# A change to a kernel

A Trainium2 kernel in raw Bass. Each change is traced through the code before it is run; then its result is given, and at the end why.

## The inputs

From the reference program:

~~~python
D_MODEL = 1024
BATCH = 1
SEQ = 256
DEPTH = 1
CHUNK = 64
CONV_W = D_MODEL // 2
CONV_K = 3
N_HEADS = 8
HEAD_DIM = 64
ATT_W = N_HEADS * HEAD_DIM
IDX_HEADS = 4
IDX_DIM = 64
IDX_TOPK = 256
IDX_SCALE = (IDX_HEADS * IDX_DIM) ** -0.5
SPLIT_SIZES = (CONV_W, CONV_W, CONV_W,
               ATT_W, ATT_W, ATT_W,
               IDX_HEADS * IDX_DIM, IDX_DIM, IDX_HEADS,
               D_MODEL, D_MODEL)
IN_W = sum(SPLIT_SIZES)
N_EXPERTS = 32
TOP_K = 4
D_FF = D_MODEL
SWIGLU_LIMIT = 7.0
SWIGLU_ALPHA = 1.702
EXPERT_BLOCK = 256
EPS = 1e-6
kernel_name = 'hybrid_conv_dsa_moe_adaln_block'
_drawn_inputs = setup_inputs
def setup_inputs(seed: int = 0) -> dict:
    key = jax.random.key(seed)
    ks = jax.random.split(key, 20)
    f32 = jnp.float32
    def dense(k, shape, fan_in):
        return jax.random.normal(k, shape, f32) * fan_in ** -0.5
    def gain(k, shape):
        return 1.0 + 0.1 * jax.random.normal(k, shape, f32)
    def bias(k, shape, s):
        return s * jax.random.normal(k, shape, f32)
    L = DEPTH
    return {
        'x': jax.random.normal(ks[0], (BATCH, SEQ, D_MODEL), f32),
        'c': jax.random.normal(ks[1], (BATCH, D_MODEL), f32),
        'w_ada': dense(ks[2], (L, D_MODEL, 6 * D_MODEL), D_MODEL),
        'b_ada': bias(ks[3], (L, 6 * D_MODEL), 0.02),
        'norm1_g': gain(ks[4], (L, D_MODEL)),
        'w_in': dense(ks[5], (L, D_MODEL, IN_W), D_MODEL),
        'conv_w': dense(ks[6], (L, CONV_K, CONV_W), CONV_K),
        'q_norm_g': gain(ks[7], (L, HEAD_DIM)),
        'k_norm_g': gain(ks[8], (L, HEAD_DIM)),
        'w_conv_out': dense(ks[9], (L, CONV_W, D_MODEL), CONV_W),
        'w_attn_out': dense(ks[10], (L, ATT_W, D_MODEL), ATT_W),
        'w_o': dense(ks[11], (L, D_MODEL, D_MODEL), D_MODEL),
        'norm2_g': gain(ks[12], (L, D_MODEL)),
        'w_router': dense(ks[13], (L, D_MODEL, N_EXPERTS), D_MODEL),
        'b_router': bias(ks[14], (L, N_EXPERTS), 0.01),
        'w_gate_up': dense(ks[15], (L, N_EXPERTS, D_MODEL, 2 * D_FF), D_MODEL),
        'b_gate_up': bias(ks[16], (L, N_EXPERTS, 2 * D_FF), 0.02),
        'w_down': dense(ks[17], (L, N_EXPERTS, D_FF, D_MODEL), D_FF),
        'b_down': bias(ks[18], (L, N_EXPERTS, D_MODEL), 0.02),
    }
def setup_inputs(seed=0):
    import zlib
    import numpy as np
    out = dict(_drawn_inputs(seed))
    spreads = {}
    factors = {'q_norm_g': 3.949, 'k_norm_g': 4.021, 'b_router': 3.2, 'b_gate_up': 8.0, 'b_down': 8.0}
    for name, (base, spread) in spreads.items():
        noise = np.random.default_rng([zlib.crc32(name.encode()), seed]).standard_normal(out[name].shape)
        drawn = base * np.exp(spread * noise) if base else spread * noise
        out[name] = __import__('jax').numpy.asarray(drawn.astype(out[name].dtype))
    for name, factor in factors.items():
        out[name] = (out[name] * factor).astype(out[name].dtype)
    return out
~~~

## The kernel

This version passes the check below. Parts that the changes do not touch are left out, as marked.

~~~python
from contextlib import ExitStack
import concourse.bass as bass
from concourse import mybir
F32 = mybir.dt.float32
BF16 = mybir.dt.bfloat16
I32 = mybir.dt.int32
U32 = mybir.dt.uint32
ALU = mybir.AluOpType
ACT = mybir.ActivationFunctionType
AX_X = mybir.AxisListType.X
P = 128
D = 1024
T = 256
NT = T // P
KC = D // P
CONV = 512
HEADS = 8
HD = 64
# ... lines 19 to 22 left out
EXPERTS = 32
ROUTE = 4
# ... lines 25 to 28 left out
EPS = 1e-6
# ... lines 30 to 32 left out
BANK = 512
# ... lines 34 to 48 left out
JOBS = (["qi", "kiwi", "q0", "q1", "k0", "k1", "v0", "v1", "xin0", "xin1", "gc0", "gc1", "mod4", "mod5", "gb0", "gb1",
         "mod6", "mod7", "ga0", "ga1", "ga2", "ga3", "mod8", "mod9", "gB0", "gB1", "gB2", "gB3", "mod10", "mod11"]
        + [f"pa{n}" for n in range(4)] + [f"pb{n}" for n in range(4)] + [f"wo{n}" for n in range(4)])
JOB = {name: i for i, name in enumerate(JOBS)}
UNITS = 2 * 4
FIRST_UNIT_JOB = JOB["xin0"]
def hybrid_block(nc, x, c, w_ada, b_ada, norm1_g, w_in, conv_w, q_norm_g, k_norm_g, w_conv_out, w_attn_out, w_o,
                 norm2_g, w_router, b_router, w_gate_up, b_gate_up, w_down, b_down, out):
    with ExitStack() as ctx:
        def sb(name, shape, dt=F32):
            return ctx.enter_context(nc.sbuf_tensor(name, shape, dt))
        def sem(name):
            return ctx.enter_context(nc.semaphore(name))
        ps = ctx.enter_context(nc.psum_tensor("ps", [P, 8, BANK], F32))
        ring = sb("ring", [P, RING, SLOT])
        xs = sb("xs", [P, NT, D])
        modacc = sb("modacc", [P, 2, D])
        featT = sb("featT", [P, 2048])
        work = sb("work", [P, 4096])
        g1_row = sb("g1_row", [P, D])
        a2_row = sb("a2_row", [P, D])
        sh2_row = sb("sh2_row", [P, D])
        g2_row = sb("g2_row", [P, D])
        prod = sb("prod", [P, BANK])
        iota = sb("iota", [P, T])
        ident = sb("ident", [P, P])
# ... lines 75 to 80 stand in the diff
        br = sb("br", [1, EXPERTS])
        vec = sb("vec", [P, 64])
        rank = sb("rank", [P, NT, EXPERTS])
        gate = sb("gate", [P, NT, EXPERTS])
        counts = sb("counts", [1, EXPERTS], I32)
# ... lines 86 to 91 left out
        v_tok = ov[:, 6144:7168].rearrange("p (i n) -> p i n", i=NT)
        yA = ov[:, 4096:5120].rearrange("p (c t) -> p c t", t=T)
        qT = ov[:, 7168:8192].rearrange("p (c t) -> p c t", t=T)
        kT = ov[:, 8192:9216].rearrange("p (c t) -> p c t", t=T)
        qiT = ov[:, 9216:9728].rearrange("p (c t) -> p c t", t=T)
        kiT = ov[:, 9728:9984]
        gains = ov[:, 9984:10112].rearrange("p (a d) -> p a d", a=2)
# ... lines 99 to 107 stand in the diff
        am = work[:, 1536:2048].rearrange("p (i s) -> p i s", i=NT)
        sq = work[:, 2048:2560]
        lg = work[:, 2048:3072].rearrange("p (b h s) -> p b h s", b=2, h=2)
        pT = work[:, 3072:4096].rearrange("p (b h s t) -> p b h s t", b=2, h=2, s=2)
        h2 = work[:, 0:2048].rearrange("p (i n) -> p i n", i=NT)
        bd = work[0:EXPERTS, 2048:3072]
        bias3 = work[0:96, 3072:4096].bitcast(BF16)
        bias_raw = modacc[0:96, :, :].rearrange("p i n -> p (i n)")
        part = [modacc[:, 0, :].bitcast(BF16).rearrange("p (i n) -> p i n", i=NT),
                modacc[:, 1, :].bitcast(BF16).rearrange("p (i n) -> p i n", i=NT),
                g1_row[:, :].bitcast(BF16).rearrange("p (i n) -> p i n", i=NT)]
        gT = prod[0:EXPERTS, 0:T]
# ... lines 120 to 133 left out
        silu_c = vec[:, 0:8]
# ... lines 135 to 138 left out
        ms = vec[:, 40:42]
        rstd = vec[:, 42:44]
# ... lines 141 to 143 left out
        hs = sb("hs", [P, 32])
        rt = sb("rt", [P, 64])
        lr = sb("lr", [P, NT, EXPERTS])
        idx8 = sb("idx8", [P, NT, 8], U32)
        m_b = sb("m_b", [P, NT, EXPERTS], BF16)
        hit = work[:, 0:256].rearrange("p (i k e) -> p i k e", i=NT, k=ROUTE)
        hit_g = work[:, 256:512].rearrange("p (i k e) -> p i k e", i=NT, k=ROUTE)
        mask = work[:, 512:576].rearrange("p (i e) -> p i e", i=NT)
        landed = [sem(f"landed{s}") for s in range(RING)]
        w_used = sem("w_used")
        ada_steps = sem("ada_steps")
        x_in = sem("x_in")
# ... lines 156 to 163 stand in the diff
        consts = sem("consts")
        dve_step = sem("dve_step")
# ... lines 166 to 175 left out
        mod_summed = sem("mod_summed")
# ... lines 177 to 179 left out
        job_done = sem("job_done")
# ... lines 181 to 201 left out
        x1_ready = sem("x1_ready")
        sumsq2 = sem("sumsq2")
        ms2_done = sem("ms2_done")
        std2_done = sem("std2_done")
        h2_ready = sem("h2_ready")
        h2_T = sem("h2_T")
        h2T_dve = sem("h2T_dve")
        h2T_act = sem("h2T_act")
        part0 = sem("part0")
        rest0 = sem("rest0")
        part1 = sem("part1")
        parts_ready = sem("parts_ready")
        router_done = sem("router_done")
        top_ready = sem("top_ready")
        top_exp = sem("top_exp")
        mask_b_ready = sem("mask_b_ready")
        gates_ready = sem("gates_ready")
        rank_done = sem("rank_done")
        gate_T = sem("gate_T")
        gT_ready = sem("gT_ready")
# ... lines 222 to 238 left out
        main_sems = (onehot_ready, sg_ready, gathered, xg_ready, gu_done, glu_ready, lin_ready, prod_ready,
# ... lines 240 to 247 left out
        GLU, LIN, AUX, YB = 4, 5, 6, 7
        MORE_PASSES = range(1, T // SLOTS)
        def slot(item):
            return ring[:, ITEM[item] % FRONT_RING, :]
# ... lines 252 to 254 left out
        def turns(eng, body):
            body(0, 0)
            with eng.Fori(0, (EXPERTS - 2) // 3) as group:
                for j in range(3):
                    body(1 + j, group)
            body(EXPERTS - 1, 0)
# ... lines 261 to 266 stand in the diff
                    if was[0] == "ada":
                        sp.wait_ge(ada_steps, KC * (was[1] + 1))
                    else:
                        sp.wait_ge(w_used, PE_ITEMS.index(was) + 1)
# ... lines 271 to 286 left out
            def load_expert(first, group):
# ... lines 288 to 306 left out
                if first == 0:
                    sp.wait_ge(merged, 4)
            turns(sp, load_expert)
            for i in range(NT):
                sp.wait_ge(fin_ready, i + 1)
                sp.dma_start(out[0, i * P:(i + 1) * P, :], xs[:, i, :]).then_inc(out_done, 16)
            sp.wait_ge(out_done, 16 * NT)
        @block.gpsimd
        def _(pool):
            pool.memset(ident[:], 0.0).then_inc(consts, 1)
# ... lines 317 to 325 stand in the diff
                               pattern=[[1, P]], channel_multiplier=-1).then_inc(consts, 1)
# ... lines 327 to 339 stand in the diff
            pool.wait_ge(gu_bias_in, 48)
            pool.wait_ge(pv_done, UNITS)
            n = 0
            for r in range(3):
                rs = slice(32 * r, 32 * r + 32)
                for step in range(r + 1):
                    if step:
                        pool.tensor_tensor(bias_raw[rs, :], bias_raw[rs, :], bias3[rs, :], ALU.subtract)\
                            .then_inc(bias_steps, 1)
                        n += 1
                        pool.wait_ge(bias_steps, n)
# ... lines 351 to 356 stand in the diff
            def step(ins):
# ... lines 358 to 372 stand in the diff
            for i in range(NT):
                act.activation(featT[:, 0:D], xs[:, i, :], ACT.Square, accum_out=ms[:, i:i + 1]).then_inc(sumsq1, 1)
                act.wait_ge(sumsq1, i + 1)
            act.wait_ge(ms1_done, 1)
            act.activation(rstd[:, :], ms[:, :], ACT.Sqrt).then_inc(std1_done, 1)
            act.wait_ge(xT_done, 1)
            act.wait_ge(mod1_ready, 1)
# ... lines 380 to 385 stand in the diff
                act.activation(dst, ps[:, 4 + j % 2, :], func, scale=scale).then_inc(bank_read[j % 2], 1)
            def fold(ap):
                return ap.rearrange("p c t -> p (c t)")
            job_copy("qi", fold(qiT))
            j = JOB["kiwi"]
            act.wait_ge(job_done, j + 1)
            step(act.activation(kiT, ps[:, 5, 0:T], ACT.Copy))
            act.activation(vec[:, 32:40], ps[:, 5, T:T + 8], ACT.Copy, scale=IDX_SCALE).then_inc(bank_read[1], 1)
# ... lines 394 to 400 left out
                                   ACT.Relu).then_inc(relu_done, 1)
            for i in range(NT):
# ... lines 403 to 412 stand in the diff
                               ACT.Copy).then_inc(qkT_ready, 1)
            def softmax_exp(u):
                i, w = u // 4, P * (u // 4 + 1)
                act.wait_ge(max_ready, u + 1)
                for h in range(2):
                    act.activation(lg[:, u % 2, h, 0:w], lg[:, u % 2, h, 0:w], ACT.Exp, bias=neg_max[:, u % 2, h:h + 1],
                                   accum_out=row_sum[:, u % 2, h:h + 1]).then_inc(exp_done, 1)
# ... lines 420 to 432 left out
            for name in JOBS[FIRST_UNIT_JOB:JOB["pa0"]]:
# ... lines 434 to 451 left out
                    probs_T_copy(k // 2)
                if k % 2 == 0 and k // 2 < UNITS:
# ... lines 454 to 474 stand in the diff
                               bias=rt[:, 24 + i:25 + i], accum_out=rt[:, 26 + i:27 + i]).then_inc(top_exp, 1)
            def evacuate_gather(sems, dst, v):
                act.wait_ge(sems[2], v)
                act.activation(dst, ps[:, AUX, :], ACT.Copy).then_inc(sems[3], 1)
# ... lines 479 to 488 left out
            def expert(first, group):
# ... lines 490 to 502 left out
                evacuate_transposes(main_sems, sgT, e + 1)
# ... lines 504 to 506 left out
        def _(dve):
            n_step = [0]
            def step(ins):
                n_step[0] += 1
# ... lines 511 to 524 stand in the diff
            dve.tensor_copy(small[:, 0:28], ps[:, 7, 0:28]).then_inc(rows_out, 1)
            dve.wait_ge(sig_c_done, 1)
            dve.wait_ge(rows_out, 1)
            dve.tensor_tensor(silu_c, small[:, 0:8], sig_c, ALU.mult).then_inc(silu_done, 1)
            dve.wait_ge(silu_done, 1)
            dve.wait_ge(sumsq1, 2)
            dve.tensor_scalar(ms[:, :], ms[:, :], 1.0 / D, EPS, ALU.mult, ALU.add).then_inc(ms1_done, 1)
# ... lines 532 to 546 left out
            for i in range(NT):
# ... lines 548 to 551 left out
                for h in range(1, IDX_HEADS):
                    ins = dve.scalar_tensor_tensor(out=s, in0=relu[:, h % 2, h // 2, 0:w], scalar=wi[:, i, h:h + 1],
# ... lines 554 to 613 left out
            for name in JOBS[FIRST_UNIT_JOB:JOB["pa0"]]:
                j = JOB[name]
                n = int(name[-1])
                bank = ps[:, 4 + j % 2, :]
# ... lines 618 to 649 left out
            for n in range(4):
# ... lines 651 to 654 left out
                dve.wait_ge(job_done, j + 1)
                dve.wait_ge(bank_read[jg % 2], jg // 2 + 1)
                dve.tensor_tensor(s, ps[:, 4 + j % 2, :], s, ALU.mult).then_inc(bank_read[j % 2], 1)
# ... lines 658 to 664 stand in the diff
                dve.wait_ge(job_done, j + 1)
                if n:
                    dve.wait_ge(x1_ready, n)
# ... lines 668 to 725 stand in the diff
                ins.then_inc(sems[0], 1)
            def build_scatter(sems, e, lo):
                for i in range(NT):
                    ins = dve.tensor_scalar(sg[:, i], iota[:, lo].unsqueeze(1).broadcast_to([P, 2, SLOTS]),
                                            rank[:, i, bass.ds(e, 1)], gate[:, i, bass.ds(e, 1)], ALU.is_equal, ALU.mult)
                ins.then_inc(sems[1], 1)
            def pick_expert(e):
                dve.tensor_copy(pick_e[0:96, :], pick[:, bass.ds(e, 1)].broadcast_to([96, SLOTS])).then_inc(pick_ready, 1)
            def swiglu(sems, v):
# ... lines 735 to 743 left out
                dve.tensor_tensor(act_v, lin, sig, ALU.mult).then_inc(sems[9], 1)
            def evacuate_y(sems, bank, dst, v):
                dve.wait_ge(sems[13], v)
# ... lines 747 to 755 stand in the diff
                e = dve.snap(first + 3 * group)
                count = dve.value_load(counts[0:1, bass.ds(e, 1)])
# ... lines 758 to 761 left out
                with dve.If(count > SLOTS):
                    with dve.Fori(1, T // SLOTS) as p:
                        with dve.If(count > p * SLOTS):
# ... lines 765 to 770 left out
                            evacuate_y(more_sems, AUX, y_o, v)
                            dve.reg_add(more, more, 1)
                buffers_free()
                if first < EXPERTS - 1:
                    build_onehot(main_sems, e + 1, first_places)
                build_scatter(main_sems, e, first_places)
                swiglu(main_sems, e + 1)
                if first < EXPERTS - 1:
                    pick_expert(e + 1)
                evacuate_y(main_sems, YB, y, e + 1)
            turns(dve, expert)
            dve.wait_ge(acc_done, 1)
            for i in range(NT):
                for half in range(2):
                    cols = slice(half * BANK, (half + 1) * BANK)
                    step(dve.tensor_tensor(prod[:], ps[:, 2 * i + half, :], g2_row[:, cols], ALU.mult))
                    ins = dve.tensor_tensor(xs[:, i, cols], xs[:, i, cols], prod[:], ALU.add)
# ... lines 788 to 792 left out
        def _(pe):
# ... lines 794 to 796 left out
            def feature_job(name, cols, item, src=hT, kc=KC, m=BANK):
# ... lines 798 to 801 left out
                for n, at in enumerate(cols):
                    for k in range(kc):
                        ins = pe.matmul(ps[:, 4 + j % 2, n * T:(n + 1) * T], w[:, k, at:at + P], src[:, k, :],
                                        start=(k == 0), stop=(k == kc - 1))
# ... lines 806 to 813 stand in the diff
                for i in range(NT):
                    ins = pe.transpose(ps[:, k // 2, (k % 2) * T + i * P:(k % 2) * T + (i + 1) * P],
                                       xn[:, i, k * P:(k + 1) * P], ident[:])
            ins.then_inc(xT_done, 1)
            pe.wait_ge(rows_out, 1)
# ... lines 819 to 826 stand in the diff
            used = [0]
            block_last = {"kiwi": ("in", "idx"), "q1": ("in", "q"), "k1": ("in", "k"), "v1": ("in", "v"),
# ... lines 829 to 837 left out
            def job(name):
                j = JOB[name]
                bank = ps[:, 4 + j % 2, :]
# ... lines 841 to 843 left out
                elif name == "kiwi":
# ... lines 845 to 850 left out
                    for i in range(NT):
                        for k in range(KC):
                            ins = pe.matmul(bank[:, T + 4 * i:T + 4 * i + 4], hT[:, k, i * P:(i + 1) * P],
                                            w[:, k, WI - QI:WI - QI + 4], start=(k == 0), stop=(k == KC - 1),
                                            skip_group_check=True)
# ... lines 856 to 868 left out
                    finish(feature_job(name, (2 * m * P, (2 * m + 1) * P), item=("in", f"{name[:-1]}{n // 2}")))
                elif name[:3] == "mod":
# ... lines 871 to 878 stand in the diff
                        pe.nop().then_inc(mod_summed, 1)
                elif name[:2] in ("pa", "pb"):
                    if name == "pa0":
                        pe.wait_ge(bank_read[0], JOB["gb0"] // 2 + 1)
                        pe.wait_ge(bank_read[1], JOB["gb1"] // 2 + 1)
# ... lines 884 to 887 left out
                else:
                    i, half = n // 2, n % 2
# ... lines 890 to 904 left out
            for i in range(NT):
                w = P * (i + 1)
                for h in range(IDX_HEADS):
                    half = slice(64 * (h % 2), 64 * (h % 2) + 64)
# ... lines 909 to 919 left out
            def logits(u):
# ... lines 921 to 926 left out
                for h in range(2):
                    half = slice(64 * h, 64 * h + 64)
# ... lines 929 to 941 left out
            def values(u):
# ... lines 943 to 946 left out
                if u == 0:
                    pe.wait_ge(bank_read[1], JOB["v1"] // 2 + 1)
                for h in range(2):
                    for s in range(n):
                        head = 2 * hp + h
                        ins = pe.matmul(ps[64 * h:64 * h + 64, 7, (u % 2) * P:(u % 2) * P + P],
# ... lines 953 to 959 stand in the diff
                    values(k // 2 - 1)
                if k % 2 == 1 and k // 2 < UNITS:
# ... lines 962 to 1001 stand in the diff
                    n = 0
                    for h in part:
                        for i in range(NT):
                            ins = pe.matmul(ps[:, AUX, k * SLOTS:(k + 1) * SLOTS], h[:, i, k * P:(k + 1) * P],
                                            onehot[:, i, :], start=(n == 0), stop=(n == 5))
                            n += 1
                ins.then_inc(sems[2], 1)
            def wait_sixth(first, group, q):
# ... lines 1010 to 1012 left out
            def gate_up(sems, src, first, group, main):
                for j in range(2):
                    for bank, at in ((GLU, 0), (LIN, FF)):
                        pe.matmul(ps[64 * j:64 * j + 64, bank, :], pick_e[0:96, :],
                                  bias3[:, at + j * BANK:at + (j + 1) * BANK], start=True, stop=False,
                                  skip_group_check=True)
# ... lines 1019 to 1049 left out
            def scatter(sems, src, rows_t, v, last=False):
                pe.wait_ge(sems[14], v)
                pe.wait_ge(sems[12], v)
                for i in range(NT):
                    for j in range(2):
# ... lines 1055 to 1065 stand in the diff
                e = pe.snap(first + 3 * group)
                count = pe.value_load(counts[0:1, bass.ds(e, 1)])
# ... lines 1068 to 1072 left out
                with pe.If(count > SLOTS):
                    with pe.Fori(1, T // SLOTS) as p:
                        with pe.If(count > p * SLOTS):
# ... lines 1076 to 1079 left out
                            gate_up(more_sems, xg_o, first, group, False)
                            turn_act(more_sems, v)
                            down(more_sems, AUX, first, group, False, v)
# ... lines 1083 to 1085 left out
                gate_up(main_sems, xg, first, group, True)
                if first < EXPERTS - 1:
# ... lines 1088 to 1093 stand in the diff
                pe.wait_ge(down_done, e + 1)
                pe.nop().then_inc(w_used, 1)
            turns(pe, expert)
            scatter(main_sems, y, sgT, EXPERTS, last=True).then_inc(acc_done, 1)
_INS = ['x', 'c', 'w_ada', 'b_ada', 'norm1_g', 'w_in', 'conv_w', 'q_norm_g', 'k_norm_g', 'w_conv_out', 'w_attn_out',
# ... lines 1099 to 1114 left out
~~~

## The check

Each version is built for the chip and then run in the instruction-level simulator with its race detector on. The run must end, and the outputs must be finite and agree with the reference within bounds. A version can fail by a data race, a semaphore race, a deadlock, NaN or inf, wrong values, a read of memory that it has not written, or a refusal by the build. The simulator fills memory that was never written with NaN and refuses most reads of bytes that still belong to an earlier tile.

## Change 1, to the kernel above

~~~diff
--- before.py
+++ after.py
@@ -75,6 +75,7 @@
         ones = sb("ones", [P, P])
         before = sb("before", [P, P], BF16)
         ones_b = sb("ones_b", [P, P], BF16)
+        zeros_b = sb("zeros_b", [1, P], BF16)
         pick = sb("pick", [96, EXPERTS])
         small = sb("small", [P, 32])
         wr = sb("wr", [P, KC, EXPERTS])
@@ -99,9 +100,10 @@
         xinS = ov[:, 10112:11136].rearrange("p (c t) -> p c t", t=T)
         conv_u = ov[:, 11136:12168].rearrange("p (c t) -> p c t", t=T + 2)
         rows = prod[0:28, 0:P]
+        ada_bias = prod[32:44, :]
         hT = featT[:, :].rearrange("p (c t) -> p c t", t=T)
         mT = hT
-        h2T = hT
+        h2T = featT[:, :].rearrange("p (i k t) -> p i k t", i=NT, k=KC)
         relu = work[:, 0:1024].rearrange("p (b h t) -> p b h t", b=2, h=2)
         yB = work[:, 0:1024].rearrange("p (c t) -> p c t", t=T)
         score = work[:, 1024:1536].rearrange("p (i s) -> p i s", i=NT)
@@ -156,8 +158,6 @@
         rows_in = sem("rows_in")
         small_in = sem("small_in")
         gains_in = sem("gains_in")
-        ada_bias_in = [sem(f"ada_bias_in{i}") for i in range(2)]
-        modacc_zero = sem("modacc_zero")
         down_bias_in = sem("down_bias_in")
         gu_bias_in = sem("gu_bias_in")
         bias_steps = sem("bias_steps")
@@ -261,6 +261,11 @@
         block = ctx.enter_context(nc.Block())
         @block.sync
         def _(sp):
+            sp.dma_start(rows[0:8, :], c.rearrange("b (k p) -> (b k) p", p=P)).then_inc(rows_in, 16)
+            sp.dma_start(rows[8:16, :], norm1_g.rearrange("b (k p) -> (b k) p", p=P)).then_inc(rows_in, 16)
+            sp.dma_start(rows[16:28, :], conv_w.rearrange("b j (k p) -> (b j k) p", p=P)).then_inc(rows_in, 16)
+            sp.dma_start(ada_bias, b_ada.rearrange("b (k n) -> (b k) n", n=BANK)).then_inc(rows_in, 16)
+            sp.dma_start(xs[:], x[0].rearrange("(i p) n -> p i n", p=P)).then_inc(x_in, 16)
             for i, (kind, n) in enumerate(STREAM):
                 if i >= FRONT_RING:
                     was = STREAM[i - FRONT_RING]
@@ -317,9 +322,10 @@
             pool.memset(ones[:], 1.0).then_inc(consts, 1)
             pool.memset(ones_b[:], 1.0).then_inc(consts, 1)
             pool.memset(pick[:], 0.0).then_inc(consts, 1)
+            pool.memset(zeros_b[:], 0.0).then_inc(consts, 1)
             pool.iota(iota[:], [[1, T]], base=0, channel_multiplier=0,
                       allow_small_or_imprecise_dtypes=True).then_inc(consts, 1)
-            pool.wait_ge(consts, 5)
+            pool.wait_ge(consts, 6)
             pool.affine_select(out=ident[:], in_=ident[:], compare_op=ALU.not_equal, fill=1.0, base=0,
                                pattern=[[-1, P]], channel_multiplier=1).then_inc(consts, 1)
             pool.affine_select(out=before[:], in_=ones_b[:], compare_op=ALU.is_gt, fill=0.0, base=0,
@@ -327,13 +333,7 @@
             for r in range(3):
                 pool.affine_select(out=pick[:], in_=pick[:], compare_op=ALU.not_equal, fill=1.0, base=-32 * r,
                                    pattern=[[-1, EXPERTS]], channel_multiplier=1).then_inc(consts, 1)
-                pool.wait_ge(consts, 8 + r)
-            for p in range(6):
-                if p >= 2:
-                    pool.wait_ge(mod_summed, p - 1)
-                pool.memset(modacc[:, p % 2, :], 0.0).then_inc(modacc_zero, 1)
-                pool.wait_ge(modacc_zero, p + 1)
-                pool.dma_start(modacc[0:1, p % 2, :], b_ada[0:1, p * D:(p + 1) * D]).then_inc(ada_bias_in[p % 2], 16)
+                pool.wait_ge(consts, 9 + r)
             pool.wait_ge(mod_summed, 6)
             for r in range(3):
                 pool.dma_start(bias_raw[32 * r:32 * r + 32, :], b_gate_up[0]).then_inc(gu_bias_in, 16)
@@ -351,6 +351,15 @@
                     pool.tensor_copy(bias3[rs, :], bias_raw[rs, :]).then_inc(bias_steps, 1)
                     n += 1
                     pool.wait_ge(bias_steps, n)
+            for i in range(NT):
+                pool.wait_ge(part0, i + 1)
+                pool.wait_ge(h2_T, i + 1)
+                pool.tensor_tensor(h2[:, i, :], h2[:, i, :], part[0][:, i, :], ALU.subtract).then_inc(rest0, 1)
+                pool.wait_ge(rest0, i + 1)
+                pool.wait_ge(part1, i + 1)
+                pool.wait_ge(x1_ready, 4)
+                pool.tensor_tensor(part[2][:, i, :], h2[:, i, :], part[1][:, i, :], ALU.subtract)\
+                    .then_inc(parts_ready, 1)
         @block.scalar
         def _(act):
             n_step = [0]
@@ -358,15 +367,6 @@
                 n_step[0] += 1
                 ins.then_inc(act_step, 1)
                 act.wait_ge(act_step, n_step[0])
-            act.dma_start(xs[:], x[0].rearrange("(i p) n -> p i n", p=P)).then_inc(x_in, 16)
-            act.dma_start(rows[0:8, :], c.rearrange("b (k p) -> (b k) p", p=P)).then_inc(rows_in, 16)
-            act.dma_start(rows[8:16, :], norm1_g.rearrange("b (k p) -> (b k) p", p=P)).then_inc(rows_in, 16)
-            act.dma_start(rows[16:28, :], conv_w.rearrange("b j (k p) -> (b j k) p", p=P)).then_inc(rows_in, 16)
-            act.dma_start(wr[:], w_router[0].rearrange("(k p) e -> p k e", p=P)).then_inc(small_in, 16)
-            act.dma_start(br[:], b_router[0:1, :]).then_inc(small_in, 16)
-            act.dma_start(a2_row[:], norm2_g[0:1, :].broadcast_to([P, D])).then_inc(small_in, 16)
-            act.dma_start(gains[:, 0, :], q_norm_g[0:1, :].broadcast_to([P, HD])).then_inc(gains_in, 16)
-            act.dma_start(gains[:, 1, :], k_norm_g[0:1, :].broadcast_to([P, HD])).then_inc(gains_in, 16)
             act.wait_ge(rows_out, 1)
             act.activation(sig_c, small[:, 0:8], ACT.Sigmoid).then_inc(sig_c_done, 1)
             act.wait_ge(x_in, 16)
@@ -380,6 +380,11 @@
             for k in range(4, KC):
                 act.activation(hT[:, k, :], ps[:, k // 2, (k % 2) * T:(k % 2 + 1) * T], ACT.Identity, bias=sh1[:, k:k + 1],
                                scale=a1[:, k:k + 1]).then_inc(hT_act, 1)
+            act.dma_start(wr[:], w_router[0].rearrange("(k p) e -> p k e", p=P)).then_inc(small_in, 16)
+            act.dma_start(br[:], b_router[0:1, :]).then_inc(small_in, 16)
+            act.dma_start(a2_row[:], norm2_g[0:1, :].broadcast_to([P, D])).then_inc(small_in, 16)
+            act.dma_start(gains[:, 0, :], q_norm_g[0:1, :].broadcast_to([P, HD])).then_inc(gains_in, 16)
+            act.dma_start(gains[:, 1, :], k_norm_g[0:1, :].broadcast_to([P, HD])).then_inc(gains_in, 16)
             def job_copy(name, dst, func=ACT.Copy, scale=1.0):
                 j = JOB[name]
                 act.wait_ge(job_done, j + 1)
@@ -403,10 +408,10 @@
                 job_copy(f"q{i}", q_tok[:, i, :])
             for i in range(NT):
                 job_copy(f"k{i}", k_tok[:, i, :])
-            for i in range(NT):
-                job_copy(f"v{i}", v_tok[:, i, :])
             act.wait_ge(head_ms, 1)
             act.activation(hs[:], hs[:], ACT.Sqrt).then_inc(head_std, 1)
+            for i in range(NT):
+                job_copy(f"v{i}", v_tok[:, i, :])
             for n, dst in enumerate((qT, qT, kT, kT)):
                 act.wait_ge(qk_T, n + 1)
                 act.activation(dst[:, :, (n % 2) * P:(n % 2) * P + P], ps[:, n, :].rearrange("p (c t) -> p c t", c=4),
@@ -454,21 +459,32 @@
                     softmax_exp(k // 2)
             act.wait_ge(pv_done, UNITS)
             act.dma_start(bd, b_down[0]).then_inc(down_bias_in, 16)
-            for i in range(NT):
+            def square_sum(i):
                 act.wait_ge(x1_ready, 2 * i + 2)
-                act.activation(ps[:, 6:8, :], xs[:, i, :].rearrange("p (b n) -> p b n", b=2), ACT.Square,
-                               accum_out=ms[:, i:i + 1]).then_inc(sumsq2, 1)
-                act.wait_ge(sumsq2, i + 1)
-            act.wait_ge(ms2_done, 1)
-            act.activation(rstd[:, :], ms[:, :], ACT.Sqrt).then_inc(std2_done, 1)
-            act.wait_ge(h2_ready, 2)
-            act.wait_ge(bias_steps, 9)
-            act.activation(part[0], h2, ACT.Copy).then_inc(part0, 1)
-            act.wait_ge(h2_T, 1)
-            for b in range(2, 4):
-                act.activation(fold(h2T[:, 2 * b:2 * b + 2, :]), ps[:, b, :], ACT.Copy).then_inc(h2T_act, 1)
-            act.wait_ge(rest0, 1)
-            act.activation(part[1], h2, ACT.Copy).then_inc(part1, 1)
+                act.activation(h2[:, i, :], xs[:, i, :], ACT.Square, accum_out=ms[:, i:i + 1]).then_inc(sumsq2, 1)
+            def root(i):
+                act.wait_ge(ms2_done, i + 1)
+                act.activation(rstd[:, i:i + 1], ms[:, i:i + 1], ACT.Sqrt).then_inc(std2_done, 1)
+            def h2T_copy(i):
+                act.wait_ge(h2_T, i + 1)
+                act.wait_ge(job_done, len(JOBS))
+                act.activation(h2T[:, i, 4:8, :], ps[:, 2 * i + 1, :].rearrange("p (k t) -> p k t", k=4), ACT.Copy)\
+                   .then_inc(h2T_act, 1)
+            def split(i):
+                act.wait_ge(h2_ready, i + 1)
+                if i == 0:
+                    act.wait_ge(bias_steps, 9)
+                act.activation(part[0][:, i, :], h2[:, i, :], ACT.Copy).then_inc(part0, 1)
+                act.wait_ge(rest0, i + 1)
+                act.activation(part[1][:, i, :], h2[:, i, :], ACT.Copy).then_inc(part1, 1)
+            square_sum(0)
+            root(0)
+            split(0)
+            square_sum(1)
+            h2T_copy(0)
+            root(1)
+            h2T_copy(1)
+            split(1)
             for i in range(NT):
                 act.wait_ge(top_ready, i + 1)
                 act.activation(rt[:, 16 + 4 * i:20 + 4 * i], rt[:, 8 * i:8 * i + 4], ACT.Exp,
@@ -511,14 +527,19 @@
                 ins.then_inc(dve_step, 1)
                 dve.wait_ge(dve_step, n_step[0])
             def ada_pair(p):
-                dve.wait_ge(ada_bias_in[p % 2], 16 * (p // 2 + 1))
+                if p >= 2:
+                    dve.wait_ge(mod_summed, p - 1)
                 for b in (2 * p, 2 * p + 1):
                     wait_landed(dve, ("ada", b))
                     acc = modacc[:, p % 2, (b % 2) * BANK:(b % 2 + 1) * BANK]
                     for k in range(KC):
-                        dve.scalar_tensor_tensor(out=acc, in0=slot(("ada", b))[:, k * BANK:(k + 1) * BANK],
-                                                 scalar=silu_c[:, k:k + 1], in1=acc, op0=ALU.mult,
-                                                 op1=ALU.add).then_inc(ada_steps, 1)
+                        w = slot(("ada", b))[:, k * BANK:(k + 1) * BANK]
+                        if k == 0:
+                            ins = dve.tensor_scalar(acc, w, silu_c[:, 0:1], None, ALU.mult)
+                        else:
+                            ins = dve.scalar_tensor_tensor(out=acc, in0=w, scalar=silu_c[:, k:k + 1], in1=acc,
+                                                           op0=ALU.mult, op1=ALU.add)
+                        ins.then_inc(ada_steps, 1)
                         dve.wait_ge(ada_steps, KC * b + k + 1)
             dve.memset(conv_u[:, :, 0:2], 0.0)
             dve.wait_ge(rows_T, 1)
@@ -658,7 +679,7 @@
                 dve.wait_ge(bank_read[j % 2], j // 2 + 1)
                 dve.tensor_tensor(m, m, s, ALU.add).then_inc(merged, 1)
             dve.wait_ge(bank_read[1], JOB["mod5"] // 2 + 1)
-            for n in range(4):
+            def residual(n):
                 i, half = n // 2, n % 2
                 j = JOB[f"wo{n}"]
                 cols = slice(half * BANK, (half + 1) * BANK)
@@ -668,58 +689,50 @@
                 dve.tensor_tensor(prod[:], ps[:, 4 + j % 2, :], g1_row[:, cols], ALU.mult).then_inc(bank_read[j % 2], 1)
                 dve.wait_ge(bank_read[j % 2], j // 2 + 1)
                 dve.tensor_tensor(xs[:, i, cols], xs[:, i, cols], prod[:], ALU.add).then_inc(x1_ready, 1)
-            dve.wait_ge(sumsq2, 2)
-            dve.tensor_scalar(ms[:, :], ms[:, :], 1.0 / D, EPS, ALU.mult, ALU.add).then_inc(ms2_done, 1)
-            dve.wait_ge(std2_done, 1)
-            step(dve.reciprocal(rstd[:, :], rstd[:, :]))
-            for i in range(NT):
+            def norm2_ms(i):
+                dve.wait_ge(sumsq2, i + 1)
+                dve.tensor_scalar(ms[:, i:i + 1], ms[:, i:i + 1], 1.0 / D, EPS, ALU.mult, ALU.add).then_inc(ms2_done, 1)
+            def norm2_rows(i):
+                dve.wait_ge(std2_done, i + 1)
+                step(dve.reciprocal(rstd[:, i:i + 1], rstd[:, i:i + 1]))
                 step(dve.scalar_tensor_tensor(out=h2[:, i, :], in0=xs[:, i, :], scalar=rstd[:, i:i + 1], in1=a2_row[:],
                                               op0=ALU.mult, op1=ALU.mult))
                 dve.tensor_tensor(h2[:, i, :], h2[:, i, :], sh2_row[:], ALU.add).then_inc(h2_ready, 1)
-            dve.wait_ge(h2_T, 1)
-            for b in range(2):
-                dve.tensor_copy(h2T[:, 2 * b:2 * b + 2, :].rearrange("p c t -> p (c t)"), ps[:, b, :])\
+            def h2T_copy(i):
+                dve.wait_ge(h2_T, i + 1)
+                dve.wait_ge(job_done, len(JOBS))
+                dve.tensor_copy(h2T[:, i, 0:4, :], ps[:, 2 * i, :].rearrange("p (k t) -> p k t", k=4))\
                    .then_inc(h2T_dve, 1)
-            dve.wait_ge(part0, 1)
-            dve.wait_ge(h2_ready, 2)
-            dve.tensor_tensor(h2, h2, part[0], ALU.subtract).then_inc(rest0, 1)
-            dve.wait_ge(rest0, 1)
-            dve.wait_ge(part1, 1)
-            dve.tensor_tensor(part[2], h2, part[1], ALU.subtract).then_inc(parts_ready, 1)
-            dve.wait_ge(parts_ready, 1)
-            dve.wait_ge(consts, 10)
-            dve.wait_ge(router_done, 1)
-            step(dve.tensor_copy(lr[:], ps[:, AUX, 0:NT * EXPERTS].rearrange("p (i e) -> p i e", i=NT)))
-            for i in range(NT):
+            idxf = rt[:, 28:36].rearrange("p (i k) -> p i k", i=NT)
+            def route(i):
+                dve.wait_ge(router_done, i + 1)
+                step(dve.tensor_copy(lr[:, i, :], ps[:, AUX + i, 0:EXPERTS]))
                 step(dve.max(rt[:, 8 * i:8 * i + 8], lr[:, i, :]))
                 dve.tensor_scalar(rt[:, 24 + i:25 + i], rt[:, 8 * i:8 * i + 1], -1.0, None, ALU.mult)\
                    .then_inc(top_ready, 1)
                 step(dve.max_index(idx8[:, i, :], rt[:, 8 * i:8 * i + 8], lr[:, i, :]))
-            step(dve.tensor_copy(rt[:, 28:36].rearrange("p (i k) -> p i k", i=NT), idx8[:, :, 0:ROUTE]))
-            idxf = rt[:, 28:36].rearrange("p (i k) -> p i k", i=NT)
-            for i in range(NT):
+                step(dve.tensor_copy(idxf[:, i, :], idx8[:, i, 0:ROUTE]))
                 step(dve.tensor_tensor(hit[:, i], iota[:, 0:EXPERTS].unsqueeze(1).broadcast_to([P, ROUTE, EXPERTS]),
                                        idxf[:, i, :].unsqueeze(2).broadcast_to([P, ROUTE, EXPERTS]), ALU.is_equal))
                 step(dve.tensor_reduce(mask[:, i, :], hit[:, i].rearrange("p k e -> p e k"), AX_X, ALU.add))
-            dve.tensor_copy(m_b[:], mask).then_inc(mask_b_ready, 1)
-            dve.wait_ge(top_exp, 2)
-            step(dve.reciprocal(rt[:, 26:28], rt[:, 26:28]))
-            for i in range(NT):
-                step(dve.tensor_scalar(rt[:, 16 + 4 * i:20 + 4 * i], rt[:, 16 + 4 * i:20 + 4 * i], rt[:, 26 + i:27 + i],
-                                       None, ALU.mult))
-                step(dve.tensor_tensor(hit_g[:, i], hit[:, i],
-                                       rt[:, 16 + 4 * i:20 + 4 * i].unsqueeze(2).broadcast_to([P, ROUTE, EXPERTS]),
-                                       ALU.mult))
-                dve.tensor_reduce(gate[:, i, :], hit_g[:, i].rearrange("p k e -> p e k"), AX_X, ALU.add)\
-                   .then_inc(gates_ready, 1)
+                dve.tensor_copy(m_b[:, i, :], mask[:, i, :]).then_inc(mask_b_ready, 1)
+            dve.wait_ge(consts, 11)
+            residual(0)
+            residual(1)
+            norm2_ms(0)
+            norm2_rows(0)
+            residual(2)
+            residual(3)
+            h2T_copy(0)
+            norm2_ms(1)
+            norm2_rows(1)
+            route(0)
+            h2T_copy(1)
+            route(1)
             dve.wait_ge(rank_done, 1)
-            step(dve.scalar_tensor_tensor(out=rank[:], in0=ps[:, YB, 0:NT * EXPERTS].rearrange("p (i e) -> p i e", i=NT),
+            step(dve.scalar_tensor_tensor(out=rank[:], in0=ps[:, GLU, 0:NT * EXPERTS].rearrange("p (i e) -> p i e", i=NT),
                                           scalar=1.0, in1=mask, op0=ALU.add, op1=ALU.mult))
             step(dve.tensor_scalar(rank[:], rank[:], -1.0, None, ALU.add))
-            step(dve.tensor_copy(counts[:], ps[0:1, YB, NT * EXPERTS:(NT + 1) * EXPERTS]))
-            dve.wait_ge(gate_T, 1)
-            dve.tensor_copy(gT, ps[0:EXPERTS, AUX, 128:128 + T]).then_inc(gT_ready, 1)
-            dve.wait_ge(gates_ready, 2)
             def build_onehot(sems, e, lo):
                 for i in range(NT):
                     ins = dve.tensor_scalar(onehot[:, i, :], iota[:, lo], rank[:, i, bass.ds(e, 1)], None, ALU.is_equal)
@@ -747,9 +760,23 @@
                 dve.tensor_copy(dst, ps[:, bank, :]).then_inc(sems[14], 1)
             first_places = slice(0, SLOTS)
             build_onehot(main_sems, 0, first_places)
+            step(dve.tensor_copy(counts[:], ps[0:1, GLU, NT * EXPERTS:(NT + 1) * EXPERTS]))
             pick_expert(0)
             dve.wait_ge(pick_ready, 1)
             dve.nop().then_inc(routed, 1)
+            dve.wait_ge(top_exp, 2 * NT)
+            step(dve.reciprocal(rt[:, 26:28], rt[:, 26:28]))
+            for i in range(NT):
+                step(dve.tensor_scalar(rt[:, 16 + 4 * i:20 + 4 * i], rt[:, 16 + 4 * i:20 + 4 * i], rt[:, 26 + i:27 + i],
+                                       None, ALU.mult))
+                step(dve.tensor_tensor(hit_g[:, i], hit[:, i],
+                                       rt[:, 16 + 4 * i:20 + 4 * i].unsqueeze(2).broadcast_to([P, ROUTE, EXPERTS]),
+                                       ALU.mult))
+                dve.tensor_reduce(gate[:, i, :], hit_g[:, i].rearrange("p k e -> p e k"), AX_X, ALU.add)\
+                   .then_inc(gates_ready, 1)
+            dve.wait_ge(gate_T, 1)
+            dve.tensor_copy(gT, ps[0:EXPERTS, YB, 0:T]).then_inc(gT_ready, 1)
+            dve.wait_ge(gates_ready, 2)
             more = dve.alloc_register("dve_more")
             dve.reg_mov(more, 0)
             def expert(first, group):
@@ -806,8 +833,8 @@
                 return ins
             def finish(ins):
                 ins.then_inc(job_done, 1)
-            pe.wait_ge(consts, 6)
-            pe.wait_ge(rows_in, 48)
+            pe.wait_ge(consts, 7)
+            pe.wait_ge(rows_in, 64)
             pe.transpose(ps[:, 7, 0:28], rows, ident[0:28, 0:28]).then_inc(rows_T, 1)
             pe.wait_ge(xn_ready, 2)
             for k in range(KC):
@@ -819,8 +846,11 @@
             for p in range(2):
                 pe.wait_ge(ada_steps, 2 * KC * (p + 1))
                 for k in range(KC):
-                    ins = pe.matmul(ps[:, 7, 32 + 8 * p + k:33 + 8 * p + k], modacc[:, p, k * P:(k + 1) * P],
-                                    ones[:, 0:1], start=True, stop=True)
+                    o = ps[:, 7, 32 + 8 * p + k:33 + 8 * p + k]
+                    b = 2 * p + k // 4
+                    pe.matmul(o, modacc[:, p, k * P:(k + 1) * P], ones[:, 0:1], start=True, stop=False)
+                    ins = pe.matmul(o, ada_bias[:, (k % 4) * P:(k % 4 + 1) * P], ident[32:44, 32 + b:33 + b],
+                                    start=False, stop=True)
                 ins.then_inc(mod_summed, 1)
             pe.wait_ge(hT_dve, 4)
             pe.wait_ge(hT_act, 4)
@@ -871,8 +901,10 @@
                     b = int(name[3:])
                     wait_bank(j)
                     pe.wait_ge(ada_steps, KC * (b + 1))
-                    ins = pe.matmul(bank, ones[:], modacc[:, (b // 2) % 2, (b % 2) * BANK:(b % 2 + 1) * BANK],
-                                    start=True, stop=True)
+                    pe.matmul(bank, ones[:], modacc[:, (b // 2) % 2, (b % 2) * BANK:(b % 2 + 1) * BANK],
+                              start=True, stop=False)
+                    ins = pe.matmul(bank, ident[32:44, 32 + b:33 + b].broadcast_to([12, P]), ada_bias,
+                                    start=False, stop=True)
                     finish(ins)
                     if b % 2:
                         pe.wait_ge(job_done, j + 1)
@@ -953,7 +985,7 @@
                                         v_tok[:, s, head * HD:(head + 1) * HD], pT[:, u % 2, h, s, :],
                                         start=(s == 0), stop=(s == n - 1), skip_group_check=True)
                 ins.then_inc(pv_done, 1)
-            for name in JOBS[FIRST_UNIT_JOB:]:
+            for name in JOBS[FIRST_UNIT_JOB:JOB["wo3"]]:
                 job(name)
                 k = JOB[name] - FIRST_UNIT_JOB
                 if k >= 2 and k % 2 == 0 and k // 2 - 1 < UNITS:
@@ -962,40 +994,49 @@
                     probs_transpose(k // 2)
                 if k % 2 == 0 and k // 2 < UNITS:
                     logits(k // 2)
+            def turn_h2(i):
+                pe.wait_ge(h2_ready, i + 1)
+                for k in range(KC):
+                    ins = pe.transpose(ps[:, 2 * i + k // 4, (k % 4) * P:(k % 4 + 1) * P],
+                                       h2[:, i, k * P:(k + 1) * P], ident[:])
+                ins.then_inc(h2_T, 1)
+            def router(i):
+                pe.wait_ge(h2T_dve, i + 1)
+                pe.wait_ge(h2T_act, i + 1)
+                o = ps[:, AUX + i, 0:EXPERTS]
+                for k in range(KC):
+                    pe.matmul(o, h2T[:, i, k, :], wr[:, k, :], start=(k == 0), stop=False)
+                pe.matmul(o, ones[0:1, :], br[:], start=False, stop=True).then_inc(router_done, 1)
+            turn_h2(0)
+            job("wo3")
             pe.wait_ge(job_done, len(JOBS))
             pe.nop().then_inc(w_used, 2)
-            for i in range(NT):
-                pe.wait_ge(h2_ready, i + 1)
-                for k in range(KC):
-                    ins = pe.transpose(ps[:, k // 2, (k % 2) * T + i * P:(k % 2) * T + (i + 1) * P],
-                                       h2[:, i, k * P:(k + 1) * P], ident[:])
-            ins.then_inc(h2_T, 1)
-            pe.wait_ge(h2T_dve, 2)
-            pe.wait_ge(h2T_act, 2)
             pe.wait_ge(small_in, 48)
-            for i in range(NT):
-                o = ps[:, AUX, i * EXPERTS:(i + 1) * EXPERTS]
-                for k in range(KC):
-                    pe.matmul(o, h2T[:, k, i * P:(i + 1) * P], wr[:, k, :], start=(k == 0), stop=False)
-                ins = pe.matmul(o, ones[0:1, :], br[:], start=False, stop=True)
-            ins.then_inc(router_done, 1)
-            pe.wait_ge(consts, 10)
-            pe.wait_ge(mask_b_ready, 1)
-            pe.matmul(ps[:, YB, 0:32], before[:], m_b[:, 0, :], start=True, stop=True)
-            pe.matmul(ps[:, YB, 32:64], ones_b[:], m_b[:, 0, :], start=True, stop=False)
-            pe.matmul(ps[:, YB, 32:64], before[:], m_b[:, 1, :], start=False, stop=True)
-            pe.matmul(ps[:, YB, 64:96], ones_b[:], m_b[:, 0, :], start=True, stop=False)
-            pe.matmul(ps[:, YB, 64:96], ones_b[:], m_b[:, 1, :], start=False, stop=True).then_inc(rank_done, 1)
-            pe.wait_ge(gates_ready, 2)
-            for i in range(NT):
-                ins = pe.transpose(ps[0:EXPERTS, AUX, 128 + i * P:128 + (i + 1) * P], gate[:, i, :], ident[:])
-            ins.then_inc(gate_T, 1)
-            pe.wait_ge(gT_ready, 1)
-            pe.wait_ge(down_bias_in, 16)
+            router(0)
+            turn_h2(1)
+            router(1)
+            pe.wait_ge(consts, 11)
             for i in range(NT):
                 for half in range(2):
-                    pe.matmul(ps[:, 2 * i + half, :], gT[:, i * P:(i + 1) * P], bd[:, half * BANK:(half + 1) * BANK],
-                              start=True, stop=False, skip_group_check=True)
+                    pe.matmul(ps[:, 2 * i + half, :], zeros_b[:], ones_b[0:1, 0:1].broadcast_to([1, BANK]), start=True,
+                              stop=False, skip_group_check=True)
+            pe.wait_ge(mask_b_ready, 2)
+            pe.matmul(ps[:, GLU, 0:32], before[:], m_b[:, 0, :], start=True, stop=True)
+            pe.matmul(ps[:, GLU, 32:64], ones_b[:], m_b[:, 0, :], start=True, stop=False)
+            pe.matmul(ps[:, GLU, 32:64], before[:], m_b[:, 1, :], start=False, stop=True)
+            pe.matmul(ps[:, GLU, 64:96], ones_b[:], m_b[:, 0, :], start=True, stop=False)
+            pe.matmul(ps[:, GLU, 64:96], ones_b[:], m_b[:, 1, :], start=False, stop=True).then_inc(rank_done, 1)
+            def down_biases():
+                pe.wait_ge(gates_ready, 2)
+                for i in range(NT):
+                    ins = pe.transpose(ps[0:EXPERTS, YB, i * P:(i + 1) * P], gate[:, i, :], ident[:])
+                ins.then_inc(gate_T, 1)
+                pe.wait_ge(gT_ready, 1)
+                pe.wait_ge(down_bias_in, 16)
+                for i in range(NT):
+                    for half in range(2):
+                        pe.matmul(ps[:, 2 * i + half, :], gT[:, i * P:(i + 1) * P], bd[:, half * BANK:(half + 1) * BANK],
+                                  start=False, stop=False, skip_group_check=True)
             def gather(sems, v):
                 pe.wait_ge(sems[0], v)
                 for k in range(KC):
@@ -1055,11 +1096,10 @@
                         ins = pe.matmul(ps[:, 2 * i + j, :], rows_t[64 * j:64 * j + 64, i * P:(i + 1) * P],
                                         src[64 * j:64 * j + 64, :], start=False, stop=last, skip_group_check=True)
                 return ins
-            pe.wait_ge(parts_ready, 1)
-            pe.wait_ge(part1, 1)
+            pe.wait_ge(parts_ready, 2)
+            gather(main_sems, 1)
             pe.wait_ge(routed, 1)
             pe.wait_ge(bias_steps, 9)
-            gather(main_sems, 1)
             more = pe.alloc_register("pe_more")
             pe.reg_mov(more, 0)
             def expert(first, group):
@@ -1088,6 +1128,8 @@
                     gather(main_sems, e + 2)
                 if first:
                     scatter(main_sems, y, sgT, e)
+                else:
+                    down_biases()
                 turn_act(main_sems, e + 1)
                 pe.nop().then_inc(w_used, 1)
                 down(main_sems, YB, first, group, True, e + 1)
~~~

### Trace

1. Hunks in the diff's order.
- A new `zeros_b` [1,128] BF16; `ada_bias = prod[32:44, :]`; `h2T` becomes [i, k, t] over featT.
- `ada_bias_in` and `modacc_zero` are removed.
- SP loads rows, `ada_bias` and xs first; `rows_in` now totals 64.
- Pool: `consts` grows by one, the modacc zero/bias loop goes, and a rest0/parts_ready loop is added.
- ACT: DMAs move later, the v copies follow the head square root, and norm2/split become per-i.
- DVE: `ada_pair` starts with `tensor_scalar`; residual, norm2 and route become per-i. The wait on `parts_ready` goes, ranks are read from GLU, and gate work moves after `routed`.
- PE: bias matmuls from `ada_bias`; `turn_h2`/`router` per i into banks 0-3 and 6-7; zeros matmuls; ranks in GLU. `down_biases` moves into `expert` for first == 0.

2. `consts`: ident, ones, ones_b, pick, zeros_b and iota give 6. The ident select gives 7, before gives 8, and the picks give 9, 10, 11. The waits are 6, 7, `9 + r` and 11. All agree.

3. Are the bias operands legal and loaded? `ident[32:44, 32+b:33+b]` has its 1 in row 32+b, so it selects row b of the 12x512 view of b_ada. Both operands start at partition 32. PE waits for `rows_in` 64, the total of four DMAs. The start=True matmul on a column sets its bit, and the start=False one adds. A later k clears only bits, as the Trainium skill's PSUM page says, so finished columns keep their data.

4. Is `ada_bias` overwritten early? The first printed overwrite is `residual`, which waits for its wo job; mod11 is earlier in PE's order. The left-out DVE lines may use `prod`; they are not judged.

5. modacc without the memset: at k == 0 the `tensor_scalar` writes all 512 columns and reads none. For p = 2, `mod_summed >= 1` says that pair 0 was consumed; for p = 5, `>= 4` says pair 3 was. The removed Pool chain carried the same wait. The moved ACT loads keep their semaphores, though some of their readers' waits are left out.

6. Norm2 chain: DVE residual(0), (1) give `x1_ready` 2; ACT square_sum(0) gives `sumsq2` 1; then come ms, root and rows, giving `h2_ready` 1. PE turn_h2(0) gives `h2_T` 1. ACT split(0) gives `part0` 1, Pool gives `rest0` 1, ACT gives `part1` 1. Residual(2), (3) need wo2 and wo3; wo3 follows turn_h2(0), which needs only `h2_ready` 1. The i = 1 pass closes in the same way. Nothing circular stands here. The featT copies wait for `job_done, len(JOBS)`, so wo3's reads of mT are over.

7. `hit` is `work[:, 0:256]` and mask `work[:, 512:576]`, inside `h2[:, 0, :]` = work[:, 0:1024]. Did a removed wait protect them? DVE once waited for `parts_ready` before routing; now `route(0)` waits only for `router_done` 1. Pool's `part[2][:, 0, :] = h2[:, 0, :] - part[1]` needs `part1` 1 and `x1_ready` 4. `sumsq2` 2 places ACT's split(0) before DVE's norm2_ms(1), which covers the first subtraction through `rest0` 1. It does not cover Pool's second read. No printed wait puts that read before DVE's write of hit. This is an unordered pair. In time Pool has a head start: its one subtraction can run while square_sum(1), root(1) and two 1024-wide DVE operations take place.

8. PSUM: router(1) writes bank 7 while route(0) reads bank 6. The zeros matmuls on banks 0-3 follow router(1), which waited for both copies of both i, so their readers are done. GLU (bank 4) takes ranks after `mask_b_ready` 2, which follows every residual read. `zeros_b` is a K=1 BF16 operand and was filled by `consts` 11. No conflict appears here.

9. Gate move: who lets whom go first? On DVE, before `turns(dve, expert)`, the order is:
- `build_onehot(main_sems, 0, first_places)`: `onehot_ready` becomes 1.
- counts, pick, `routed`, then gates: `gates_ready` 2.
- `dve.wait_ge(gate_T, 1)`.
- only then `expert`, whose `build_onehot(main_sems, e + 1, first_places)` would make `onehot_ready` 2.

10. On PE, `gather(main_sems, 1)` waits for `onehot_ready` 1 and passes, and so does `routed`. In expert(0), e = 0: `gate_up(main_sems, xg, first, group, True)`, then under `if first < EXPERTS - 1:` comes `gather(main_sems, e + 2)`. Its first line is `pe.wait_ge(sems[0], v)` with v = 2, and `main_sems[0]` is `onehot_ready`. `down_biases()` follows it, and `gate_T` is incremented only there.

11. Can another line break the circle? PE needs `onehot_ready` 2 before it can issue the transposes that raise `gate_T`. DVE needs `gate_T` 1 before it enters the expert loop that makes `onehot_ready` 2. The printed increments of `sems[0]` under `main_sems` are those of `build_onehot`, run once by then. DVE's left-out expert lines stand after the blocked wait and cannot help. The engines' own orders hold: a wait on an engine holds back what follows it. In the earlier code PE's gate transposes and `gate_T` stood before the first gather, so DVE entered its loop freely; the move to after `gather(e + 2)` closes the circle. The middle and last trips (e = 1 to 31) are never reached.

12. Ranking. The unordered read and write of work[:, 0:128] in step 7 is a real hazard and lies earlier in the program, but it depends on Pool being late. The circle `gate_T` -> `onehot_ready` 2 -> `gate_T` holds on every schedule. The forecast is that PE and DVE stop in expert 0, waiting on each other for ever, with a data race as the next likeliest report.

Verdict before the run: it deadlocks (chance of passing: 3 in 100).

### Result

The version failed with a data race.

~~~text
RaceCondition: Single-core race (core 0)
WRITE(work) without proper synchronization with prior op READ(work) which is Pool instruction #30, but this WRITE is only synchronized with Pool instructions through #29.
Prior Instruction I-387 :  PL TensorTensor wait:S[x1_ready]>=4 out=[dt.bfloat16@g1_row_set:[[2048, 128], [1, 1024]]] in=[dt.float32@work_set:[[4096, 128], [1, 1024]], dt.bfloat16@modacc_set+2048:[[4096, 128], [1, 1024]]] op=AluOpType.subtract  update:S[parts_ready]++1
Current Instruction I-1352 : DVE TensorTensor wait:S[dve_step]>=83 out=[dt.float32@work_set:[[4096, 128], [1, 128]]] in=[dt.float32@iota_set:[[256, 128], [0, 4], [1, 32]], dt.float32@rt_set+28:[[64, 128], [1, 4], [0, 32]]] op=AluOpType.is_equal  update:S[dve_step]++1
~~~

## Trying a fix

Step 7 found this race. I-387 is Pool's first subtraction into part[2], instruction #30; I-1352 is DVE's write of hit[:, 0], ordered only through #29. Waiting for `parts_ready` i + 1 before each hit write also restores order for the i = 1 read.

~~~diff
--- before.py
+++ after.py
@@ -713,4 +713,5 @@
                 step(dve.max_index(idx8[:, i, :], rt[:, 8 * i:8 * i + 8], lr[:, i, :]))
                 step(dve.tensor_copy(idxf[:, i, :], idx8[:, i, 0:ROUTE]))
+                dve.wait_ge(parts_ready, i + 1)
                 step(dve.tensor_tensor(hit[:, i], iota[:, 0:EXPERTS].unsqueeze(1).broadcast_to([P, ROUTE, EXPERTS]),
                                        idxf[:, i, :].unsqueeze(2).broadcast_to([P, ROUTE, EXPERTS]), ALU.is_equal))
@@ -765,5 +766,5 @@
             dve.wait_ge(pick_ready, 1)
             dve.nop().then_inc(routed, 1)
-            dve.wait_ge(top_exp, 2 * NT)
+            dve.wait_ge(top_exp, NT)
             step(dve.reciprocal(rt[:, 26:28], rt[:, 26:28]))
             for i in range(NT):
@@ -1129,6 +1130,4 @@
                 if first:
                     scatter(main_sems, y, sgT, e)
-                else:
-                    down_biases()
                 turn_act(main_sems, e + 1)
                 pe.nop().then_inc(w_used, 1)
@@ -1136,4 +1135,5 @@
                 pe.wait_ge(down_done, e + 1)
                 pe.nop().then_inc(w_used, 1)
+            down_biases()
             turns(pe, expert)
             scatter(main_sems, y, sgT, EXPERTS, last=True).then_inc(acc_done, 1)
~~~

Pool's `parts_ready` increments need nothing that DVE does after its new waits, so those close the race without a circle. Two hidden stops are mended too: `down_biases` now precedes expert 0, breaking the circle of steps 9 to 11, and `top_exp` is awaited at NT, since the printed ACT loop raises it only twice. Left-out lines, above all any further `top_exp` increment or buffer overlap, are the remaining risk. Chance of passing: 80 in 100.

The patched version passed the check.

The passing run confirms that the three changes together satisfy the check; the patched version was not run on a chip, and no hunk was tested alone. The wait cures the race but adds more order than needed: Pool's i = 1 read is `work[:, 1024:2048]`, while `hit[:, 1]` is `work[:, 128:256]`, so `parts_ready` 1 would do for both writes of `hit`. Whether a buffer in the left-out lines needs the second count is not shown. Calling `down_biases()` before `turns(pe, expert)` gives up the overlap with expert 0's `gate_up`.

## Why change 1 failed

The rule is the detector's: an unordered write after a read is an error whatever the timing. Before the change DVE did this subtraction itself and held `dve.wait_ge(parts_ready, 1)` before routing; the change moved the subtraction to Pool and also dropped that wait, with nothing in its place. The Trainium skill's overview also calls unsynchronised access by two engines a real hazard, so a chip could get a wrong `part[2]` (not run).

The trace in hindsight. Step 12 went wrong. Step 7 had the exact pair: "No printed wait puts that read before DVE's write of hit". It was then discounted because "it depends on Pool being late". The detector asks for an order, not for bad timing, and `route(0)` stands before the gate code, so the pair is met first.

Step 9 passed the gates on to `gates_ready` 2 without counting `dve.wait_ge(top_exp, 2 * NT)`. That wants 4, while the one printed increment, in a loop over `range(NT)`, gives 2. By the printed lines DVE would stop there, so it would not reach the `gate_T` wait of steps 10 and 11, whose circle is sound in itself (not run). On either ground DVE would stop before its expert loop, not in expert 0 as step 12 has it.

The patched version has neither: it waits for `NT`, and PE calls `down_biases()` before it enters the expert loop, so `gate_T` no longer stands behind the wait for `onehot_ready` 2.

To carry over. When work moves to another engine, check that each later overwrite of its inputs is ordered after its last read, by a wait on it or through a chain of waits. An unordered pair earlier in the program is reported before a certain hang that comes later, whatever the likely timing.
